# A change to a kernel

A Trainium2 kernel in raw Bass. Each change is traced through the code before it is run; then its result is given, and at the end why.

## The inputs

From the reference program:

~~~python
D_MODEL = 1024
BATCH = 1
SEQ = 512
DEPTH = 1
D_FF = 2816
MACARON_WEIGHT = 0.5
NORM_EPS = 1e-6
CONV_WIDTH = 4
MLSTM_HEADS = 4
MLSTM_HEAD_DIM = 128
MLSTM_WIDTH = MLSTM_HEADS * MLSTM_HEAD_DIM
MLSTM_CHUNK = 64
NSA_HEADS = 8
NSA_KV_GROUPS = 2
NSA_HEADS_PER_GROUP = NSA_HEADS // NSA_KV_GROUPS
NSA_HEAD_DIM = 64
NSA_WIDTH = NSA_HEADS * NSA_HEAD_DIM
NSA_KV_WIDTH = NSA_KV_GROUPS * NSA_HEAD_DIM
CMP_BLOCK = 32
CMP_STRIDE = 16
CMP_HIDDEN = 256
SEL_BLOCK = 64
N_SELECT = 16
WINDOW = 256
NSA_QUERY_BLOCK = 32
FORCE_SCORE = 1e4
NEG_BIG = -1e30
IN_SPLITS = (MLSTM_WIDTH, MLSTM_WIDTH, MLSTM_WIDTH, MLSTM_WIDTH, 2 * MLSTM_HEADS,
             NSA_WIDTH, NSA_KV_WIDTH, NSA_KV_WIDTH, NSA_KV_WIDTH, NSA_KV_WIDTH, NSA_KV_WIDTH, NSA_KV_WIDTH,
             3 * NSA_HEADS, D_MODEL, D_MODEL)
D_IN = sum(IN_SPLITS)
kernel_name = "hybrid_mlstm_nsa_macaron_block"
_drawn_inputs = setup_inputs
def setup_inputs(seed: int = 0) -> dict:
    key = jax.random.key(seed)
    ks = jax.random.split(key, 24)
    def nrm(k, shape, scale):
        return jax.random.normal(k, shape, jnp.float32) * scale
    L, D, F = DEPTH, D_MODEL, D_FF
    gate_b = jnp.concatenate([nrm(ks[10], (L, MLSTM_HEADS), 0.1),
                              jnp.linspace(3.0, 6.0, MLSTM_HEADS)[None, :] + nrm(ks[11], (L, MLSTM_HEADS), 0.1)], axis=-1)
    return {
        "x": nrm(ks[0], (BATCH, SEQ, D), 1.0),
        "c": nrm(ks[1], (BATCH, D), 1.0),
        "w_ada": nrm(ks[2], (L, D, 9 * D), D ** -0.5),
        "b_ada": nrm(ks[3], (L, 9 * D), 0.02),
        "norm_gains": 1.0 + nrm(ks[4], (L, 6, D), 0.05),
        "ffn_wg": nrm(ks[5], (L, 2, D, F), D ** -0.5),
        "ffn_wu": nrm(ks[6], (L, 2, D, F), D ** -0.5),
        "ffn_wd": nrm(ks[7], (L, 2, F, D), F ** -0.5),
        "w_in": nrm(ks[8], (L, D, D_IN), D ** -0.5),
        "mlstm_conv_w": nrm(ks[9], (L, CONV_WIDTH, 1, 2 * MLSTM_WIDTH), CONV_WIDTH ** -0.5),
        "mlstm_conv_b": nrm(ks[12], (L, 2 * MLSTM_WIDTH), 0.02),
        "mlstm_gate_b": gate_b,
        "mlstm_head_gain": 1.0 + nrm(ks[13], (L, MLSTM_WIDTH), 0.05),
        "cmp_pe": nrm(ks[14], (L, 2, CMP_BLOCK, NSA_HEAD_DIM), 0.1),
        "cmp_w1": nrm(ks[15], (L, 2, CMP_BLOCK * NSA_HEAD_DIM, CMP_HIDDEN), (CMP_BLOCK * NSA_HEAD_DIM) ** -0.5),
        "cmp_b1": nrm(ks[16], (L, 2, CMP_HIDDEN), 0.02),
        "cmp_w2": nrm(ks[17], (L, 2, CMP_HIDDEN, NSA_HEAD_DIM), CMP_HIDDEN ** -0.5),
        "cmp_b2": nrm(ks[18], (L, 2, NSA_HEAD_DIM), 0.02),
        "w_up_mlstm": nrm(ks[19], (L, MLSTM_WIDTH, D), MLSTM_WIDTH ** -0.5),
        "w_up_nsa": nrm(ks[20], (L, NSA_WIDTH, D), NSA_WIDTH ** -0.5),
        "w_out": nrm(ks[21], (L, D, D), D ** -0.5),
    }
def setup_inputs(seed=0):
    import zlib
    import numpy as np
    out = dict(_drawn_inputs(seed))
    spreads = {}
    factors = {'mlstm_conv_b': 8.0,
     'mlstm_head_gain': 3.198,
     'cmp_pe': 3.454,
     'cmp_b1': 30.289,
     'cmp_b2': 8.0}
    for name, (base, spread) in spreads.items():
        noise = np.random.default_rng([zlib.crc32(name.encode()), seed]).standard_normal(out[name].shape)
        drawn = base * np.exp(spread * noise) if base else spread * noise
        out[name] = jnp.asarray(drawn.astype(out[name].dtype))
    for name, factor in factors.items():
        out[name] = (out[name] * factor).astype(out[name].dtype)
    return out
~~~

## The kernel

This version passes the check below. Parts that the changes do not touch are left out, as marked.

~~~python
import concourse.bass as bass
from concourse import mybir
from contextlib import ExitStack
F32 = mybir.dt.float32
F32R = mybir.dt.float32r
BF16 = mybir.dt.bfloat16
ALU = mybir.AluOpType
ACT = mybir.ActivationFunctionType
AX = mybir.AxisListType
P = 128
T = 512
TT = T // P
D = 1024
DC = D // P
FF = 2816
FC = FF // P
COLS = 256
UP_ITERS = FF // COLS
DOWN_UNITS = 3
DOWN_K = (0, 8, 16, FC)
EPS_SUM = 1e-6 * D
# ... lines 22 to 27 stand in the diff
CB = 32
WINDOW = 256
GATE_N = 3 * NH
OFF_Q, OFF_K, OFF_V, OFF_O, OFF_IF = 0, 512, 1024, 1536, 2048
OFF_QN = 2056
OFF_KC, OFF_VC, OFF_KS, OFF_VS, OFF_KW, OFF_VW = (2568 + 128 * j for j in range(6))
OFF_GN, OFF_GA, OFF_GB = 3336, 3360, 4384
class Count:
    def __init__(self, sem):
        self.sem, self.n, self.off, self.mark = sem, 0, 0, 0
    def tick(self, ins):
        ins.then_inc(self.sem, 1)
        self.n += 1
        return self.n
    def wait(self, eng, n=None):
        eng.wait_ge(self.sem, (self.n if n is None else n) + self.off)
# ... lines 44 to 48 left out
class Plan:
    def __init__(self):
        self.bank_count = [0] * 8
        self.jobs = {}
# ... lines 53 to 57 left out
    def job(self, name, bank):
        assert name not in self.jobs, name
        self.jobs[name] = (bank, self.bank_count[bank], 0)
        self.bank_count[bank] += 1
    def loop_jobs(self, iters, body):
        before = list(self.bank_count)
        for name, bank in body:
            self.job(name, bank)
        step = [a - b for a, b in zip(self.bank_count, before)]
        for name, bank in body:
            self.jobs[name] = self.jobs[name][:2] + (step[bank],)
        self.bank_count = [b + s * iters for b, s in zip(before, step)]
    def unit(self, name, dmas=1):
        slot = self.raw_count % 2
# ... lines 72 to 77 left out
    def loop_units(self, iters, body):
        before, w0, r0 = list(self.landed_count), self.weight_count, self.raw_count
        for name in body:
            self.unit(name)
        step = [a - b for a, b in zip(self.landed_count, before)]
        wstep = self.weight_count - w0
        assert (self.raw_count - r0) % 2 == 0 and wstep % 2 == 0
        for name in body:
            slot, value, _ = self.raws[name]
# ... lines 87 to 92 left out
def build_layer(nc, x, c, w_ada, b_ada, norm_gains, ffn_wg, ffn_wu, ffn_wd, w_in, mlstm_conv_w, mlstm_conv_b,
                mlstm_gate_b, mlstm_head_gain, cmp_pe, cmp_w1, cmp_b1, cmp_w2, cmp_b2, w_up_mlstm, w_up_nsa,
                w_out, out):
    with ExitStack() as ctx:
        base = nc.sbuf_base + (-nc.sbuf_base) % 32
        at = [base]
        def sem(name):
            return ctx.enter_context(nc.semaphore(name))
# ... lines 101 to 115 left out
        w_hi = [place(f"w_hi{s}", [P, DC * COLS], F32R)[0] for s in range(2)]
        w_lo = [place(f"w_lo{s}", [P, DC * COLS], F32R)[0] for s in range(2)]
        ident, _ = place("ident", [P, P], F32)
        ones, _ = place("ones", [P, P], F32)
        col1, _ = place("col1", [P, 120], F32)
        col2, _ = place("col2", [P, 81], F32)
        ada, _ = place("ada", [P, 9 * DC], F32)
        eps_col, _ = place("eps_col", [P, 1], F32)
        silu_c, _ = place("silu_c", [P, DC], F32)
# ... lines 125 to 141 left out
        ada_w, e = place("ada_w", [P, DC, ADA_FIRST * COLS], F32, region)
        x_tok, e = place("x_tok", [P, TT, D], F32, e)
        ada_acc0, e = place("ada_acc0", [P, ADA_FIRST * COLS], F32, e)
# ... lines 145 to 209 left out
        cols, late = place("cols", [P, 2, TT, MH], F32, late)
# ... lines 211 to 222 left out
        hi_ready = sem("hi_ready")
        lo_ready = sem("lo_ready")
        w_used = sem("w_used")
        ada_summed = sem("ada_summed")
        consts_ready = sem("consts_ready")
# ... lines 228 to 234 stand in the diff
        sq_used = sem("sq_used")
        w_scaled = sem("w_scaled")
        u_hi_ready = sem("u_hi_ready")
        u_ready = sem("u_ready")
# ... lines 239 to 278 left out
        plan = Plan()
        def plan_norm(kind, s):
            plan.job((kind, s), 6)
            plan.job(("r", kind, s), 7)
        plan.job(("cols", 1), 0)
        plan.job(("cols", 2), 1)
# ... lines 285 to 291 stand in the diff
            return 2 * UP_ITERS + (2 * it + n // 3 if f == 0 else 4 + it)
        def plan_ffn_up(f):
            plan.unit(("g0", f))
            plan.loop_units(UP_ITERS, [("up", f), ("ada", "a"), ("gate", f), ("ada", "b")] if f == 0
                            else [("up", f), ("gate", f)])
            plan.loop_jobs(UP_ITERS, [(("g", f, 0), 0), (("g", f, 1), 1), (("u", f, 0), 2), (("u", f, 1), 3)]
                           + ([(("ada", "ab"), 7)] if f == 0 else []))
        def plan_ffn_down(f, following):
            for it in range(2):
                for n in range(6):
                    if (it, n) != (0, 0):
                        plan.unit(("d", f, it, n))
                    if has_ada(f, n):
                        plan.unit(("ada", f, it, n))
            for name, dmas in following:
                plan.unit(name, dmas)
            plan.loop_jobs(2, [(("y", f, n), n) for n in range(4)]
                           + [(("ada", f, n), 7) for n in (2, 5) if has_ada(f, n)])
        unit_end = {}
        def plan_unit(name, dmas, jobs, ends=True):
            plan.unit(name, dmas)
            for job, bank in jobs:
                plan.job(job, bank)
            unit_end[name] = jobs[-1][0] if ends else None
# ... lines 316 to 401 left out
        for cch in range(DC):
# ... lines 403 to 409 left out
        def job_start(eng, name, i=0):
            bank, k, step = plan.jobs[name]
            eng.wait_ge(bank_free[bank], k + 1 + i * step)
            return PS[:, bank, :]
        def job_end(ins, name):
            ins.then_inc(bank_full[plan.jobs[name][0]], 1)
        def job_result(eng, name, i=0):
            bank, k, step = plan.jobs[name]
            eng.wait_ge(bank_full[bank], k + 1 + i * step)
            return PS[:, bank, :]
        def job_read(ins, name):
            ins.then_inc(bank_free[plan.jobs[name][0]], 1)
        job_done = job_result
        mixer_used = 2
        def taken(eng, name, i=0, before=0):
            bank, k, step = plan.jobs[name]
            eng.wait_ge(bank_free[bank], k + 2 - before + i * step)
        def unit_landed(eng, name, i=0):
            slot, value, step = plan.raws[name]
            eng.wait_ge(raw_landed[slot], value + i * step)
            return raw[slot]
        def w_number(name, i=0):
            n, step = plan.weights[name]
            return n + 1 + i * step, n % 2
# ... lines 434 to 437 left out
        def chunk(t, j):
            return t[:, j * P:(j + 1) * P]
# ... lines 440 to 442 left out
        def _(sp):
            sp.dma_start(c_col[:], c.rearrange("b (p j) -> p (b j)", j=DC)).then_inc(c_landed, 16)
            sp.dma_start(x_tok[:], x[0].rearrange("(t p) d -> p t d", p=P)).then_inc(x_landed, 16)
            sp.dma_start(rows1[0:72, :], b_ada.rearrange("l (r n) -> (l r) n", n=P)).then_inc(rows_landed, 16)
            sp.dma_start(rows1[72:120, :], norm_gains.rearrange("l g (r n) -> (l g r) n", n=P)).then_inc(rows_landed, 16)
            sp.dma_start(rows2[0:32, :], mlstm_conv_w.rearrange("l w o (r n) -> (l w o r) n", n=P)).then_inc(rows_landed, 16)
            sp.dma_start(rows2[32:40, :], mlstm_conv_b.rearrange("l (r n) -> (l r) n", n=P)).then_inc(rows_landed, 16)
            sp.dma_start(rows2[40:44, :], mlstm_head_gain.rearrange("l (r n) -> (l r) n", n=P)).then_inc(rows_landed, 16)
            sp.dma_start(rows2[44:48, :], cmp_b1.rearrange("l k (r n) -> (l k r) n", n=P)).then_inc(rows_landed, 16)
            sp.dma_start(rows2[48:80, :], cmp_pe.rearrange("l k (r a) n -> (l k r) (a n)", a=2)).then_inc(rows_landed, 16)
# ... lines 453 to 462 stand in the diff
                if last[slot] is not None:
                    sp.wait_ge(*last[slot])
                return slot
            def load(name, pieces):
                slot = slot_empty(name)
                for dst, src in pieces:
                    sp.dma_start(raw[slot][:, dst[0]:dst[1]].rearrange("p (k n) -> p k n", n=dst[2]), src).then_inc(raw_landed[slot], 16)
                if name[0] == "ada":
                    ada_seen[0] += 1
                    last[slot] = (ada_summed, ada_seen[0])
                else:
                    last[slot] = (lo_ready, w_number(name)[0])
# ... lines 475 to 477 left out
            def dense(kn, n):
                return (0, kn * n, n)
            def ada_src(a):
                return ada_rows[:, :, bass.ds(a * COLS, COLS)]
# ... lines 482 to 489 stand in the diff
                def raw3(slot):
                    return raw[slot][:].rearrange("p (k n) -> p k n", n=COLS)
                def iteration(i, last_one):
                    sp.wait_ge(lo_ready, g_n + 2 * i - f)
                    sp.dma_start(raw3(wslot), rows_of(ffn_wu[0, f], 0, DC, i * COLS, COLS)).then_inc(raw_landed[wslot], 16)
                    if f == 0:
                        aslot = plan.raws[("ada", "a")][0]
                        sp.wait_ge(ada_summed, 2 * i + 1)
                        sp.dma_start(raw3(aslot), ada_src(ADA_FIRST + 2 * i)).then_inc(raw_landed[aslot], 16)
                        sp.wait_ge(lo_ready, g_n + 1 + 2 * i)
                    else:
                        sp.wait_ge(lo_ready, g_n + 2 * i)
                    src = rows_of(ffn_wd[0, f], DOWN_K[0], DOWN_K[1], 0, COLS) if last_one else \
                        rows_of(ffn_wg[0, f], 0, DC, i * COLS + COLS, COLS)
                    sp.dma_start(raw3(gslot), src).then_inc(raw_landed[gslot], 16)
                    if f == 0:
                        sp.wait_ge(ada_summed, 2 * i + 2)
                        sp.dma_start(raw3(aslot), ada_src(ADA_FIRST + 1 + 2 * i)).then_inc(raw_landed[aslot], 16)
                with sp.Fori(0, UP_ITERS - 1) as i:
                    iteration(i, False)
                iteration(UP_ITERS - 1, True)
                n_last = g_n + 2 * UP_ITERS
                if f == 0:
                    ada_seen[0] = 1 + 2 * UP_ITERS
# ... lines 514 to 527 left out
            def load_mixer():
# ... lines 529 to 531 left out
                def load_parts(name, n, parts):
                    slot = slot_empty(name)
                    for view, src in parts(raw[slot]):
                        sp.dma_start(view, src).then_inc(raw_landed[slot], 16)
# ... lines 536 to 553 left out
                for kv in range(2):
                    sp.dma_start(w2[:, kv, :, :], cmp_w2[0, kv].rearrange("(h p) e -> p h e", p=P)).then_inc(small_landed, 16)
                sp.dma_start(b2_row[:], cmp_b2[0, 1:2, :].broadcast_to([P, ND])).then_inc(small_landed, 16)
                for a in range(2):
                    sp.dma_start(g_bias[:, a:a + 1], mlstm_gate_b[0, a * MH:(a + 1) * MH].rearrange("(p o) -> p o", o=1)).then_inc(small_landed, 16)
# ... lines 559 to 585 left out
            for cch in range(1, DC, 2):
# ... lines 587 to 589 left out
                sp.dma_start(out3[:, :, at_], out_tok[:, :, at_]).then_inc(stored, 16)
            sp.wait_ge(stored, 16 * DC // 2)
        @block.gpsimd
        def _(pool):
# ... lines 594 to 597 left out
            step.wait(pool)
# ... lines 599 to 612 left out
            def add_to_h(adds):
                for cch in range(1, DC, 2):
                    pool.wait_ge(delta_ready, adds * DC + cch + 1)
                    pool.tensor_tensor(h[:, cch, :], h[:, cch, :], wt[1][:], ALU.add).then_inc(h_ready[1], 1)
            def ffn_y(f):
                return lambda cch: (("y", f, cch % 4), cch // 4)
            def mixer_constants():
# ... lines 620 to 622 left out
                step.wait(pool)
# ... lines 624 to 632 left out
                step.wait(pool)
                step.tick(pool.memset(add_c[:, :, 31:32], NEG))
                step.tick(pool.memset(keep_c[:, :, 31:32], 0.0))
                for n in range(HG):
                    step.wait(pool)
                    step.tick(pool.memset(bd[32 * n:32 * n + 32, n:n + 1], 1.0))
                step.wait(pool)
# ... lines 640 to 642 left out
                step.wait(pool)
                pool.sem_inc(mixer_consts, 1)
            def compression_blocks():
                pool.wait_ge(kv_moved, 64)
                for kv in range(2):
                    if kv:
                        pool.wait_ge(blk_hi_ready, kv)
                    for a in range(2):
# ... lines 651 to 653 left out
                        step.tick(pool.tensor_tensor(blk[:, 8 * a:8 * a + 8, :, 0:NCMP], src, pe, ALU.add))
                    step.wait(pool)
                    pool.sem_inc(blk_ready, 1)
                    pool.wait_ge(blk_hi_ready, kv + 1)
                    if kv:
# ... lines 659 to 664 stand in the diff
            compression_blocks()
            sum_y_squares(1, lambda cch: (("y1", cch),))
            add_to_h(1)
            sum_y_squares(2, ffn_y(1))
            add_to_h(2)
        @block.scalar
        def _(act):
            step = Count(act_step)
            def split_high(name, i=0, used=None, size=DC * COLS):
                n, slot = w_number(name, i)
                src = unit_landed(act, name, i)
                if used is not None:
                    act.wait_ge(w_used, used)
                act.activation(w_hi[slot][:, 0:size], src[:, 0:size], ACT.Copy).then_inc(hi_ready, 1)
# ... lines 679 to 684 left out
            def root(job):
                if job[0] == "pre":
                    act.wait_ge(tile_sums_ready, job[1] + 1)
                    act.activation(root_t[:], inv_t[:], ACT.Sqrt, bias=eps_col[:, 0:1]).then_inc(root_ready, 1)
                else:
                    src = job_result(act, job)
# ... lines 691 to 699 stand in the diff
            def ffn_up(f):
                with act.Fori(0, UP_ITERS) as i:
                    act.activation(warm[:], eps_col[:], ACT.Silu)
                    split_high(("up", f), i)
                    for j in range(2):
                        src = job_result(act, ("g", f, j), i)
                        taken(act, ("u", f, j), i, before=1)
                        job_read(act.activation(sq[j][:], src, ACT.Silu), ("g", f, j))
                    split_high(("gate", f), i)
                    for j in range(2):
                        taken(act, ("u", f, j), i)
                        act.activation(mid_hi[:, bass.ds(2 * i + j, 1), :], wt[j][:].rearrange("p (a t) -> p a t", a=1),
                                       ACT.Copy).then_inc(mid_hi_ready, 1)
            def take_y(job, sums, cch, y):
# ... lines 714 to 719 left out
                job_read(act.activation(sq[cch % 2][:], src, ACT.Square), job[0])
# ... lines 721 to 752 left out
            def conv_unit(n):
                split_after(("qk", n))
                for j in range(2):
                    cch = 2 * n + j
                    src = job_result(act, ("qk", cch))
                    act.activation(qkc[:, cch, :], src, ACT.Identity, bias=col2[:, 32 + cch:33 + cch],
                                   scale=col2[:, 24 + cch:25 + cch]).then_inc(conv_first, 1)
# ... lines 760 to 763 left out
            def mixer():
# ... lines 765 to 782 left out
                step.wait(act)
                step.tick(act.activation(row_t[:], row_t[:], ACT.Exp, scale=-1.0))
                step.wait(act)
# ... lines 786 to 798 left out
                act.activation(row_t[:], row_t[:], ACT.Exp, scale=-1.0).then_inc(em_ready, 1)
# ... lines 800 to 803 left out
                def head_exps(hd):
                    for j in range(TT):
                        act.wait_ge(arg_ready, hd * TT + j + 1)
                        act.activation(sq[j % 2][:, 0:T - j * P], sq[j % 2][:, 0:T - j * P], ACT.Exp,
                                       bias=cols[:, 0, j, hd:hd + 1]).then_inc(e_ready, 1)
                def head_squares(hd):
                    act.wait_ge(hm_ready, hd + 1)
                    step.wait(act)
# ... lines 812 to 856 left out
                step.wait(act)
                act.activation(ssm[:], ssm[:], ACT.Sqrt, bias=eps_m[:, 0:1], scale=1.0 / MD).then_inc(ssm_root, 1)
# ... lines 859 to 923 left out
            act.activation(silu_c[:], c_col[:], ACT.Silu).then_inc(silu_c_ready, 1)
            act.wait_ge(consts_ready, 1)
            load_table(ACT.Sqrt)
            for cch in range(DC):
                job_read(act.activation(h[:, cch, :], job_result(act, ("x", cch)), ACT.Copy), ("x", cch))
            for cch in range(DC):
                taken(act, ("x", cch))
                if cch >= 2:
                    act.wait_ge(sq_used, cch - 1)
# ... lines 933 to 938 stand in the diff
            root(("post", 0))
            pre_norm_squares(1)
            root(("pre", 1))
            modulate_high(1)
# ... lines 943 to 945 left out
            root(("pre", 2))
            modulate_high(2)
            ffn_up(1)
            ffn_down(1, 2, y_ffn, None)
            root(("post", 2))
            for cch in range(DC):
                src = job_result(act, ("out", cch))
                job_read(act.activation(out_tok[:, :, cch * P:(cch + 1) * P], src.rearrange("p (t n) -> p t n", t=TT),
                                        ACT.Copy), ("out", cch))
        @block.vector
        def _(dve):
            step = Count(dve_step)
            def split_low(name, i=0, size=DC * COLS):
                n, slot = w_number(name, i)
                dve.wait_ge(hi_ready, n)
                dve.tensor_tensor(w_lo[slot][:, 0:size], raw[plan.raws[name][0]][:, 0:size],
                                  w_hi[slot][:, 0:size].bitcast(F32), ALU.subtract).then_inc(lo_ready, 1)
            def sum_ada(name, i, number, half=0):
                acc = ada_acc[:, half, :]
                src = unit_landed(dve, name, i)
                for j in range(DC):
                    part = src[:, j * COLS:(j + 1) * COLS]
# ... lines 968 to 972 left out
                    ins.then_inc(dve_step if j < DC - 1 else ada_summed, 1)
# ... lines 974 to 977 left out
            def inverse_rms(job):
                if job[0] == "pre":
                    src = job_result(dve, job)
                    job_read(dve.tensor_tensor(rs[:].rearrange("p (t n) -> p t n", t=TT), src.rearrange("p (t n) -> p t n", t=TT),
                                               bcast(ident[:].unsqueeze(1), [P, TT, P]), ALU.mult), job)
                    taken(dve, job)
                    dve.tensor_reduce(inv_t[:], rs[:].rearrange("p (t n) -> p t n", t=TT), AX.X, ALU.add).then_inc(tile_sums_ready, 1)
                    dve.wait_ge(root_ready, job[1] + 1)
                else:
                    taken(dve, job)
                misc.tick(dve.reciprocal(inv_t[:], root_t[:]))
                misc.wait(dve)
                dve.tensor_tensor(rs[:].rearrange("p (t n) -> p t n", t=TT), bcast(ident[:].unsqueeze(1), [P, TT, P]),
                                  bcast(inv_t[:].unsqueeze(2), [P, TT, P]), ALU.mult).then_inc(diag_ready, 1)
            misc = Count(dve_misc)
            def gains(s):
                shift, scale, gate = (ada[:, (3 * s + j) * DC:(3 * s + j + 1) * DC] for j in range(3))
                pre = col1[:, 72 + 2 * s * DC:72 + (2 * s + 1) * DC]
                misc.tick(dve.scalar_tensor_tensor(gain_a[:], scale, 1.0, pre, ALU.add, ALU.mult))
                misc.wait(dve)
                misc.tick(dve.tensor_scalar(gain_a[:], gain_a[:], ROOT_D, None, ALU.mult))
                misc.wait(dve)
            def gains_post(s, weight):
                gate = ada[:, (3 * s + 2) * DC:(3 * s + 3) * DC]
# ... lines 1002 to 1012 stand in the diff
                for cch in range(DC):
                    if cch >= 2:
                        low(cch - 2)
                        dve.wait_ge(u_ready, base + cch - 1)
                    dve.scalar_tensor_tensor(wt[cch % 2][:], h[:, cch, :], gain_a[:, cch:cch + 1], r,
                                             ALU.mult, ALU.mult).then_inc(w_scaled, 1)
                low(DC - 2)
                low(DC - 1)
                dve.wait_ge(w_scaled, (s + 1) * DC)
                dve.sem_inc(bank_free[plan.jobs[("r", "pre", s)][0]], 1)
            def ffn_up(f):
                with dve.Fori(0, UP_ITERS) as i:
                    split_low(("up", f), i)
                    if f == 0:
                        sum_ada(("ada", "a"), i, 2 * i, 0)
                    split_low(("gate", f), i)
                    if f == 0:
                        sum_ada(("ada", "b"), i, 2 * i + 1, 1)
                    for j in range(2):
                        taken(dve, ("g", f, j), i)
                        src = job_result(dve, ("u", f, j), i)
                        job_read(dve.tensor_tensor(wt[j][:], src, sq[j][:], ALU.mult), ("u", f, j))
                    if f == 0:
                        take_ada(("ada", "ab"), i, 2 * i, 2)
                    for j in range(2):
                        dve.wait_ge(mid_hi_ready, (i + f * UP_ITERS) * 2 + j + 1)
                        at_ = bass.ds(2 * i + j, 1)
                        dve.tensor_tensor(mid_lo[:, at_, :], wt[j][:].rearrange("p (a t) -> p a t", a=1),
                                          mid_hi[:, at_, :].bitcast(F32), ALU.subtract).then_inc(mid_ready, 1)
# ... lines 1042 to 1056 left out
            def update_h(post, y):
                r = job_result(dve, ("r", "post", post))
                for cch in range(DC):
                    if cch >= 2:
                        h_updated(dve, post, cch - 2)
                    dve.scalar_tensor_tensor(wt[cch % 2][:], y[:, cch, :], gain_g[:, cch:cch + 1], r,
                                             ALU.mult, ALU.mult).then_inc(delta_ready, 1)
                    if cch % 2:
                        dve.wait_ge(delta_ready, post * DC + cch)
                        dve.tensor_tensor(h[:, cch - 1, :], h[:, cch - 1, :], wt[0][:], ALU.add).then_inc(h_ready[0], 1)
                dve.wait_ge(delta_ready, (post + 1) * DC)
                dve.sem_inc(bank_free[plan.jobs[("r", "post", post)][0]], 1)
# ... lines 1069 to 1072 left out
            def conv_taps(n):
                mixer_low(("qk", n))
                for tap in (2, 1, 0):
                    for j in range(2):
                        cch = 2 * n + j
                        dve.wait_ge(conv_first, cch + 1)
                        if tap < 2:
                            misc.wait(dve, misc.n - 1 if tap == 1 or j == 0 else misc.n)
# ... lines 1081 to 1089 left out
            def mixer():
# ... lines 1091 to 1104 left out
                misc.wait(dve)
                misc.tick(dve.tensor_tensor_scan(row_s[:], row_f[:], row_z[:], 0.0, ALU.add, ALU.add))
                misc.wait(dve)
                misc.tick(dve.tensor_tensor(row_i[:], row_i[:], row_s[:], ALU.subtract))
                misc.wait(dve)
                misc.tick(dve.tensor_tensor_scan(row_m[:], row_i[:], row_i[:], 0.0, ALU.max, ALU.max))
                misc.wait(dve)
                dve.tensor_tensor(row_t[:], row_s[:], row_m[:], ALU.add).then_inc(m_ready, 1)
                for n in range(1, 4):
                    conv_taps(n)
                def head_weights(hd):
# ... lines 1116 to 1132 left out
                    dve.sem_inc(bank_free[plan.jobs[("negM", hd)][0]], 1)
                def head_output(hd):
# ... lines 1135 to 1137 left out
                    misc.wait(dve)
                    misc.tick(dve.scalar_tensor_tensor(max_c[:, 0:TT], den[:, hd, :], -1.0, cols[:, 1, :, hd], ALU.mult, ALU.max))
                    misc.wait(dve)
                    misc.tick(dve.tensor_tensor(den[:, hd, :], den[:, hd, :], max_c[:, 0:TT], ALU.max))
                    misc.wait(dve)
                    misc.tick(dve.reciprocal(den[:, hd, :], den[:, hd, :]))
                    misc.wait(dve)
# ... lines 1145 to 1172 left out
                misc.wait(dve)
                for hd in range(MH):
                    h3 = hm[:, hd, :].rearrange("p (t e) -> p t e", t=TT)
                    dve.tensor_tensor(h3, h3, bcast(ssm[:, hd, :].unsqueeze(2), [P, TT, MD]), ALU.mult).then_inc(hm_normed, 1)
# ... lines 1177 to 1181 left out
                misc.wait(dve)
# ... lines 1183 to 1192 left out
                misc.wait(dve)
# ... lines 1194 to 1197 left out
                for t in range(TT):
# ... lines 1199 to 1207 left out
                    misc.wait(dve)
# ... lines 1209 to 1211 left out
                    misc.wait(dve)
                    misc.tick(dve.tensor_reduce(sum_c[:], p_c[:], AX.X, ALU.add))
                    misc.wait(dve)
                    misc.tick(dve.tensor_scalar(sum_c[:], sum_c[:], 1e-30, None, ALU.max))
                    misc.wait(dve)
                    misc.tick(dve.reciprocal(sum_c[:], sum_c[:]))
                    misc.wait(dve)
# ... lines 1219 to 1221 left out
                    misc.wait(dve)
                    dve.tensor_tensor(p_c[:], p_c[:], bcast(sum_c[:].unsqueeze(2), [P, NH, 32]), ALU.mult).then_inc(p_c_ready, 1)
# ... lines 1224 to 1253 left out
                for j in range(2):
# ... lines 1255 to 1262 left out
                    for n in range(4):
# ... lines 1264 to 1269 left out
                        dve.tensor_tensor(wt[n % 2][:], wt[n % 2][:], sig_a[:, cch, :], ALU.add).then_inc(merged, 1)
# ... lines 1271 to 1274 left out
            def group_output(s0):
# ... lines 1276 to 1280 left out
                misc.wait(dve)
                misc.tick(dve.tensor_tensor(w_sw[:], w_sw[:], sig_n[:, t, g * HG:(g + 1) * HG, 1:3], ALU.mult))
                misc.wait(dve)
                src = job_result(dve, ("o_nsa", t, g)).rearrange("p (h b e) -> p h b e", h=HG, b=2)
                ins = dve.tensor_tensor(o_tmp[:], src, bcast(w_sw[:].unsqueeze(3), [P, HG, 2, ND]), ALU.mult)
                job_read(ins, ("o_nsa", t, g))
# ... lines 1287 to 1290 left out
                for br in range(2):
                    misc.tick(dve.tensor_tensor(acc, acc, o_tmp[:, :, br, :], ALU.add))
                    misc.wait(dve)
            src = job_result(dve, ("cols", 1))
            job_read(dve.tensor_copy(col1[:], src[:, 0:120]), ("cols", 1))
# ... lines 1296 to 1320 stand in the diff
            gains_post(0, 0.5)
            gains(1)
            inverse_rms(("post", 0))
            update_h(0, y_ffn)
            inverse_rms(("pre", 1))
            modulate(1)
# ... lines 1327 to 1329 left out
            inverse_rms(("post", 1))
            update_h(1, y_mix)
            inverse_rms(("pre", 2))
            modulate(2)
            ffn_up(1)
            ffn_down(1, None)
            taken(dve, ("ada", 1, 2), 1)
            gains_post(2, 0.5)
            inverse_rms(("post", 2))
            update_h(2, y_ffn)
        @block.tensor
        def _(pe):
            def three_passes(ps, pairs):
                total = len(pairs)
                for n, (wh, wl, ah, al) in enumerate(pairs):
# ... lines 1345 to 1348 left out
            def unit_ready(name, i=0):
                n, slot = w_number(name, i)
                pe.wait_ge(lo_ready, n)
                return w_hi[slot], w_lo[slot]
            def k_pairs(unit, j, kn, ahi, alo, k0=0, first=True, width=COLS):
                wh, wl = unit
                return [(wh[:, k * width + j * P:k * width + (j + 1) * P], wl[:, k * width + j * P:k * width + (j + 1) * P],
                         ahi[:, k0 + k, :], alo[:, k0 + k, :]) for k in range(kn)]
            def token_sums(ps, squares, first, last):
                for t in range(TT):
                    ins = pe.matmul(ps[:, t:t + 1], chunk(squares, t), ones[:, 0:1], start=first and t == 0,
                                    stop=last and t == TT - 1)
                return ins
            def spread_inverse(kind, s):
                ps = job_start(pe, ("r", kind, s))
                pe.wait_ge(diag_ready, 2 * s + (kind == "post") + 1)
                job_end(pe.matmul(ps, ones[:], rs[:], start=True, stop=True), ("r", kind, s))
            def pre_norm(s):
                ps = job_start(pe, ("pre", s))
                for cch in range(DC):
                    pe.wait_ge(sq_ready, s * DC + cch + 1)
                    ins = pe.matmul(ps, ones[:], sq[cch % 2][:], start=(cch == 0), stop=(cch == DC - 1))
# ... lines 1371 to 1377 stand in the diff
                token_sums(ps, rs, True, False)
                for cch in (DC - 2, DC - 1):
                    taken(pe, *y_job(cch))
                    ins = token_sums(ps, sq[cch % 2], False, cch == DC - 1)
                job_end(ins, ("post", s))
                spread_inverse("post", s)
            def ada_columns(name, i, number, units=1):
                ps = job_start(pe, name, i)
                pe.wait_ge(ada_summed, number + 1 + units)
                for u in range(units):
                    for j in range(2):
# ... lines 1389 to 1398 stand in the diff
                        pe.matmul(ps[j], wh[:, at_], u_hi[:, k, :], start=(k == 0), stop=False)
                        pe.matmul(ps[j], wh[:, at_], u_lo[:, k, :], start=False, stop=False)
# ... lines 1401 to 1412 stand in the diff
                        ins = three_passes(ps, k_pairs(unit, j, DC, u_hi, u_lo))
# ... lines 1414 to 1419 stand in the diff
                base_n += 2 * (UP_ITERS - 1)
                with pe.Fori(0, 2) as i:
                    for n in range(6):
                        pe.wait_ge(lo_ready, base_n + 6 * i + n)
                        slot = (base_n + n - 1) % 2
                        k0, k1 = DOWN_K[n % 3], DOWN_K[n % 3 + 1]
                        for j in range(2):
                            name = ("y", f, n // 3 * 2 + j)
                            if n % 3 == 0:
                                ps = job_start(pe, name, i)
                            else:
                                ps = PS[:, plan.jobs[name][0], :]
                            for k in range(k1 - k0):
                                wh, wl = (w[slot][:, k * COLS + j * P:k * COLS + (j + 1) * P] for w in (w_hi, w_lo))
# ... lines 1434 to 1437 left out
                            if n % 3 == 2:
                                job_end(ins, name)
                        if n % 3 < 2:
                            ins.then_inc(w_used, 1)
                        if has_ada(f, n):
                            ada_columns(("ada", f, n), i, ada_number(f, i, n))
            def mixer():
                def unit(name):
# ... lines 1446 to 1576 left out
                def cmp_scores(t):
                    for g in range(NG):
                        rows = slice(g * ND, (g + 1) * ND)
# ... lines 1580 to 1606 left out
                def nsa_scores(s):
                    t, g, hh = STEPS[s]
                    rows = slice(g * ND, (g + 1) * ND)
# ... lines 1610 to 1651 left out
                for fc in range(4):
# ... lines 1653 to 1655 left out
                    job_end(ins, ("oT", fc))
# ... lines 1657 to 1664 left out
                chunks_as_they_come(unit(("wo", 0)), [("y1", 0), ("y1", 1)], 0, 2 * DC)
# ... lines 1666 to 1669 left out
            for cch in range(DC):
                ps = job_start(pe, ("x", cch))
                for t in range(TT):
                    ins = pe.transpose(ps[:, t * P:(t + 1) * P], x_tok[:, t, cch * P:(cch + 1) * P], ident[:])
                job_end(ins, ("x", cch))
            pe.wait_ge(rows_landed, 16 * 9)
            ps = job_start(pe, ("cols", 1))
            job_end(pe.transpose(ps[:, 0:120], rows1[:], ident[0:120, 0:120]), ("cols", 1))
# ... lines 1678 to 1697 stand in the diff
            for cch in range(DC):
                h_updated(pe, 2, cch)
                ps = job_start(pe, ("out", cch))
                for t in range(TT):
                    ins = pe.transpose(ps[:, t * P:(t + 1) * P], h[:, cch, t * P:(t + 1) * P], ident[:])
                job_end(ins, ("out", cch))
_INS = ['x', 'c', 'w_ada', 'b_ada', 'norm_gains', 'ffn_wg', 'ffn_wu', 'ffn_wd', 'w_in', 'mlstm_conv_w', 'mlstm_conv_b', 'mlstm_gate_b', 'mlstm_head_gain', 'cmp_pe', 'cmp_w1', 'cmp_b1', 'cmp_w2', 'cmp_b2', 'w_up_mlstm', 'w_up_nsa', 'w_out']
_OUTS = [((1, 512, 1024), 'float32')]
def kernel(**inputs):
# ... lines 1707 to 1718 left out
    for i, (shape, dtype) in enumerate(_OUTS):
# ... lines 1720 to 1725 left out
~~~

## The check

Each version is built for the chip and then run in the instruction-level simulator with its race detector on. The run must end, and the outputs must be finite and agree with the reference within bounds. A version can fail by a data race, a semaphore race, a deadlock, NaN or inf, wrong values, a read of memory that it has not written, or a refusal by the build. The simulator fills memory that was never written with NaN and refuses most reads of bytes that still belong to an earlier tile.

## Change 1, to the kernel above

~~~diff
--- before.py
+++ after.py
@@ -22,6 +22,10 @@
 ROOT_D = float(D) ** 0.5
 NEG = -1.0e30
 ADA_FIRST = 8
+SHIFT_A = slice(0, D // 2)
+SHIFT_B = slice(D // 2, D * 3 // 4)
+SHIFT_C = slice(D * 3 // 4, D)
+SCALE = slice(D, 2 * D)
 MH, MD = 4, 128
 NH, ND, NG, HG = 8, 64, 2, 4
 NCMP = 31
@@ -228,7 +232,11 @@
         rows_landed = sem("rows_landed")
         c_landed = sem("c_landed")
         x_landed = sem("x_landed")
-        ada_first_landed = [sem(f"ada_first_landed{j}") for j in range(DC)]
+        scale_landed = [sem(f"scale_landed{j}") for j in range(DC)]
+        shift_landed = [[sem(f"shift_{part}_landed{n}") for n in range(2)] for part in "ab"]
+        first_summed = sem("first_summed")
+        shift_c_scaled = sem("shift_c_scaled")
+        shift_c_summed = sem("shift_c_summed")
         silu_c_ready = sem("silu_c_ready")
         h_ready = [sem("h_even_ready"), sem("h_odd_ready")]
         sq_ready = sem("sq_ready")
@@ -285,7 +293,8 @@
         for cch in range(DC):
             plan.job(("x", cch), 2 + cch % 4)
         plan_norm("pre", 0)
-        plan.job(("ada0",), 0)
+        for part, bank in (("scale", 0), ("a", 1), ("bc", 0)):
+            plan.job(("ada0", part), bank)
         def has_ada(f, n):
             return n == 2 or (f == 0 and n == 5)
         def ada_number(f, it, n):
@@ -453,10 +462,13 @@
             sp.dma_start(rows2[80:81, 0:ND], cmp_b2[:, 0, :]).then_inc(rows_landed, 16)
             sp.dma_start(rows2[80:81, ND:P], cmp_b2[:, 0, :]).then_inc(rows_landed, 16)
             ada_rows = w_ada[0].rearrange("(p j) n -> p j n", j=DC)
-            def load_first_ada(j):
-                sp.dma_start(ada_w[:, j, :], ada_rows[:, j, 0:ADA_FIRST * COLS]).then_inc(ada_first_landed[j], 16)
-            for j in range(DC // 2):
-                load_first_ada(j)
+            for j in range(DC):
+                sp.dma_start(ada_w[:, j, SCALE], ada_rows[:, j, SCALE]).then_inc(scale_landed[j], 16)
+            def load_shift(part, cols):
+                for n in range(2):
+                    rows = slice(n * DC // 2, (n + 1) * DC // 2)
+                    sp.dma_start(ada_w[:, rows, cols], ada_rows[:, rows, cols]).then_inc(shift_landed[part][n], 16)
+            load_shift(0, SHIFT_A)
             last = {0: None, 1: None}
             def slot_empty(name):
                 slot = plan.raws[name][0]
@@ -482,8 +494,7 @@
             def load_ffn_up(f):
                 load(("g0", f), [(dense(DC, COLS), rows_of(ffn_wg[0, f], 0, DC, 0, COLS))])
                 if f == 0:
-                    for j in range(DC // 2, DC):
-                        load_first_ada(j)
+                    load_shift(1, slice(SHIFT_B.start, SHIFT_C.stop))
                 wslot = plan.raws[("up", f)][0]
                 gslot = plan.raws[("gate", f)][0]
                 g_n = w_number(("g0", f))[0]
@@ -659,6 +670,13 @@
                         job_done(pool, ("hid", 0))
                     pool.tensor_tensor(blk_lo[:], blk[:], blk_hi[:].bitcast(F32), ALU.subtract).then_inc(blk_lo_ready, 1)
                     pool.wait_ge(blk_lo_ready, kv + 1)
+            for j in range(1, DC):
+                pool.wait_ge(shift_c_scaled, j + 1)
+                first = ada_w[:, 0, SHIFT_C] if j == 1 else ada_acc0[:, SHIFT_C]
+                if j > 1:
+                    step.wait(pool)
+                ins = pool.tensor_tensor(ada_acc0[:, SHIFT_C], first, ada_w[:, j, SHIFT_C], ALU.add)
+                step.tick(ins) if j < DC - 1 else ins.then_inc(shift_c_summed, 1)
             sum_y_squares(0, ffn_y(0))
             add_to_h(0)
             mixer_constants()
@@ -691,9 +709,20 @@
                     job_read(act.activation(root_t[:], src[:, 0:TT], ACT.Sqrt, bias=eps_col[:, 0:1]), job)
             def load_table(func):
                 step.tick(act.activation(warm[:], eps_col[:], func))
+            def shift_c_products(half):
+                act.wait_ge(shift_landed[1][half], 16)
+                if half == 0:
+                    act.wait_ge(silu_c_ready, 1)
+                for j in range(half * DC // 2, (half + 1) * DC // 2):
+                    act.activation(ada_w[:, j, SHIFT_C], ada_w[:, j, SHIFT_C], ACT.Identity,
+                                   scale=silu_c[:, j:j + 1]).then_inc(shift_c_scaled, 1)
             def modulate_high(s):
                 shift = s * 3 * DC
                 for cch in range(DC):
+                    if s == 0 and cch % 4 == 0:
+                        taken(act, ("ada0", "a" if cch == 0 else "bc"))
+                    if s == 0 and cch == 2:
+                        shift_c_products(1)
                     act.wait_ge(w_scaled, s * DC + cch + 1)
                     act.activation(u_hi[:, cch, :], wt[cch % 2][:], ACT.Identity,
                                    bias=ada[:, shift + cch:shift + cch + 1]).then_inc(u_hi_ready, 1)
@@ -933,6 +962,7 @@
                 act.activation(sq[cch % 2][:], h[:, cch, :], ACT.Square).then_inc(sq_ready, 1)
             root(("pre", 0))
             split_high(("g0", 0))
+            shift_c_products(0)
             modulate_high(0)
             ffn_up(0)
             ffn_down(0, 0, y_ffn, ("qk", 0))
@@ -1002,11 +1032,13 @@
                 post = col1[:, 72 + (2 * s + 1) * DC:72 + (2 * s + 2) * DC]
                 misc.tick(dve.scalar_tensor_tensor(gain_g[:], gate, weight * ROOT_D, post, ALU.mult, ALU.mult))
                 misc.wait(dve)
-            def modulate(s):
+            def modulate(s, before_low=()):
                 shift = s * 3 * DC
                 r = job_result(dve, ("r", "pre", s))
                 base = (0, DC, 3 * DC)[s]
                 def low(cch):
+                    if cch in before_low:
+                        before_low[cch]()
                     dve.wait_ge(u_hi_ready, base + cch + 1)
                     dve.scalar_tensor_tensor(u_lo[:, cch, :], wt[cch % 2][:], ada[:, shift + cch:shift + cch + 1],
                                              u_hi[:, cch, :].bitcast(F32), ALU.add, ALU.subtract).then_inc(u_ready, 1)
@@ -1296,25 +1328,36 @@
             src = job_result(dve, ("cols", 2))
             job_read(dve.tensor_copy(col2[:], src[:, 0:81]), ("cols", 2))
             dve.wait_ge(silu_c_ready, 1)
-            for j in range(DC):
-                dve.wait_ge(ada_first_landed[j], 16)
-                if j == DC - 2:
-                    inverse_rms(("pre", 0))
-                if j == DC - 1:
-                    split_low(("g0", 0))
-                if j:
-                    misc.wait(dve)
-                    ins = dve.scalar_tensor_tensor(ada_acc0[:], ada_w[:, j, :], silu_c[:, j:j + 1], ada_acc0[:], ALU.mult, ALU.add)
-                else:
-                    ins = dve.tensor_scalar(ada_acc0[:], ada_w[:, 0, :], silu_c[:, 0:1], None, ALU.mult)
-                misc.tick(ins) if j < DC - 1 else ins.then_inc(ada_summed, 1)
-            src = job_result(dve, ("ada0",))
+            def first_sum(cols, landed, done):
+                for j in range(DC):
+                    dve.wait_ge(landed(j), 16)
+                    if j:
+                        misc.wait(dve)
+                        ins = dve.scalar_tensor_tensor(ada_acc0[:, cols], ada_w[:, j, cols], silu_c[:, j:j + 1],
+                                                       ada_acc0[:, cols], ALU.mult, ALU.add)
+                    else:
+                        ins = dve.tensor_scalar(ada_acc0[:, cols], ada_w[:, 0, cols], silu_c[:, 0:1], None, ALU.mult)
+                    misc.tick(ins) if j < DC - 1 else ins.then_inc(done, 1)
+            first_sum(SCALE, lambda j: scale_landed[j], first_summed)
+            inverse_rms(("pre", 0))
+            first_sum(SHIFT_A, lambda j: shift_landed[0][j * 2 // DC], first_summed)
+            def take_first(part, cols):
+                cols = slice(cols.start // P, cols.stop // P)
+                src = job_result(dve, ("ada0", part))
+                ins = dve.tensor_tensor(ada[:, cols], src[:, 0:cols.stop - cols.start], col1[:, cols], ALU.add)
+                job_read(ins, ("ada0", part))
+            def shift_a_and_weights():
+                take_first("a", SHIFT_A)
+                split_low(("g0", 0))
+            def shift_bc():
+                first_sum(SHIFT_B, lambda j: shift_landed[1][j * 2 // DC], ada_summed)
+                take_first("bc", slice(SHIFT_B.start, SHIFT_C.stop))
+                taken(dve, ("ada0", "bc"))
             taken(dve, ("cols", 1))
-            ins = dve.tensor_tensor(ada[:, 0:2 * ADA_FIRST], src[:, 0:2 * ADA_FIRST], col1[:, 0:2 * ADA_FIRST], ALU.add)
-            job_read(ins, ("ada0",))
-            taken(dve, ("ada0",))
+            take_first("scale", SCALE)
+            taken(dve, ("ada0", "scale"))
             gains(0)
-            modulate(0)
+            modulate(0, {0: shift_a_and_weights, 4: shift_bc})
             ffn_up(0)
             ffn_down(0, ("qk", 0))
             taken(dve, ("ada", 0, 5), 1)
@@ -1371,7 +1414,6 @@
                     if cch < DC - 1:
                         ins.then_inc(sq_used, 1)
                 job_end(ins, ("pre", s))
-                spread_inverse("pre", s)
             def post_norm(s, y_job):
                 ps = job_start(pe, ("post", s))
                 pe.wait_ge(ysum_ready, (s + 1) * (DC - 2))
@@ -1389,10 +1431,12 @@
                         ins = pe.matmul(ps[:, 2 * u + j:2 * u + j + 1], ada_acc[:, u, j * P:(j + 1) * P], ones[:, 0:1],
                                         start=True, stop=True)
                 job_end(ins, name)
-            def chunks_as_they_come(unit, jobs, i, u_base):
+            def chunks_as_they_come(unit, jobs, i, u_base, at_half=None):
                 wh, wl = unit
                 ps = [job_start(pe, job, i) for job in jobs]
                 for k in range(DC):
+                    if k == DC // 2 and at_half is not None:
+                        at_half()
                     pe.wait_ge(u_ready, u_base + k + 1)
                     for j, job in enumerate(jobs):
                         at_ = slice(k * COLS + j * P, k * COLS + (j + 1) * P)
@@ -1401,12 +1445,12 @@
                         ins = pe.matmul(ps[j], wl[:, at_], u_hi[:, k, :], start=False, stop=(k == DC - 1))
                         if k == DC - 1:
                             job_end(ins, job)
-            def ffn_up(f):
+            def ffn_up(f, at_half=None):
                 u_base = 3 * f * DC
-                with pe.Fori(0, UP_ITERS) as i:
-                    n0, slot = w_number(("g0", f))
+                n0, slot = w_number(("g0", f))
+                def iteration(i, at_half):
                     pe.wait_ge(lo_ready, n0 + 2 * i)
-                    chunks_as_they_come((w_hi[slot], w_lo[slot]), [("g", f, 0), ("g", f, 1)], i, u_base)
+                    chunks_as_they_come((w_hi[slot], w_lo[slot]), [("g", f, 0), ("g", f, 1)], i, u_base, at_half)
                     unit = unit_ready(("up", f), i)
                     for j in range(2):
                         ps = job_start(pe, ("u", f, j), i)
@@ -1414,6 +1458,10 @@
                         job_end(ins, ("u", f, j))
                     if f == 0:
                         ada_columns(("ada", "ab"), i, 2 * i, 2)
+                if at_half is not None:
+                    iteration(0, at_half)
+                with pe.Fori(0 if at_half is None else 1, UP_ITERS) as i:
+                    iteration(i, None)
             def ffn_down(f):
                 pe.wait_ge(mid_ready, (f + 1) * FC)
                 base_n, _ = w_number(("gate", f))
@@ -1678,20 +1726,31 @@
             ps = job_start(pe, ("cols", 2))
             job_end(pe.transpose(ps[:, 0:81], rows2[:], ident[0:81, 0:81]), ("cols", 2))
             pre_norm(0)
-            ps = job_start(pe, ("ada0",))
-            pe.wait_ge(ada_summed, 1)
-            for j in range(2 * ADA_FIRST):
-                ins = pe.matmul(ps[:, j:j + 1], chunk(ada_acc0, j), ones[:, 0:1], start=True, stop=True)
-            job_end(ins, ("ada0",))
+            def first_columns(part, cols):
+                ps = job_start(pe, ("ada0", part))
+                for n, j in enumerate(range(cols.start // P, cols.stop // P)):
+                    ins = pe.matmul(ps[:, n:n + 1], chunk(ada_acc0, j), ones[:, 0:1], start=True, stop=True)
+                job_end(ins, ("ada0", part))
+            pe.wait_ge(first_summed, 1)
+            first_columns("scale", SCALE)
+            spread_inverse("pre", 0)
+            pe.wait_ge(first_summed, 2)
+            first_columns("a", SHIFT_A)
+            def shift_bc():
+                pe.wait_ge(ada_summed, 1)
+                pe.wait_ge(shift_c_summed, 1)
+                first_columns("bc", slice(SHIFT_B.start, SHIFT_C.stop))
             def ffn_y(f):
                 return lambda cch: (("y", f, cch % 4), cch // 4)
-            ffn_up(0)
+            ffn_up(0, shift_bc)
             ffn_down(0)
             post_norm(0, ffn_y(0))
             pre_norm(1)
+            spread_inverse("pre", 1)
             mixer()
             post_norm(1, lambda cch: (("y1", cch),))
             pre_norm(2)
+            spread_inverse("pre", 2)
             ffn_up(1)
             ffn_down(1)
             post_norm(2, ffn_y(1))
~~~

### Trace

1. The diff, in its order.
- Constants: `SHIFT_A` 0:512, `SHIFT_B` 512:768, `SHIFT_C` 768:1024, `SCALE` 1024:2048.
- Semaphores: `ada_first_landed` goes; `scale_landed[8]`, `shift_landed[2][2]`, `first_summed`, `shift_c_scaled` and `shift_c_summed` come.
- Plan: job `("ada0",)` on bank 0 becomes `scale` (bank 0), `a` (bank 1), `bc` (bank 0).
- SP: eight SCALE loads, two SHIFT_A loads, then two loads of 512:1024 after `g0`.
- Pool: seven adds into `ada_acc0[:, SHIFT_C]`, after `compression_blocks` is defined and called.
- ACT: `shift_c_products`, in place on `ada_w[:, j, SHIFT_C]`; two `taken` waits in `modulate_high(0)`.
- DVE: `first_sum`, `take_first`, and hooks in `low(0)` and `low(4)`.
- PE: `spread_inverse` leaves `pre_norm`; `first_columns`; iteration 0 of `ffn_up(0)` is peeled with an `at_half` hook at `k == 4`.

2. Do the column slices cover the old range? SCALE is chunks 8..15, SHIFT_A 0..3, B plus C 4..7. `take_first` writes `ada[:, 8:16]`, `ada[:, 0:4]` and `ada[:, 4:8]` from PSUM columns starting at 0, and `first_columns` writes from `n = 0`. The old code covered 0:16, so coverage is complete.

3. Loads. `shift_landed[0][j * 2 // DC]` gives half 0 for j = 0..3 and half 1 for j = 4..7, matching `rows = slice(n * DC // 2, ...)`, which is 0:4 and 4:8. Each semaphore receives one DMA and waits for the full 16. The skill page on DMA says that only the full 16 means the data has landed, and one semaphore per transfer satisfies it. Closed.

4. SHIFT_C chain. ACT multiplies j = 0..3 after `shift_landed[1][0]`, and j = 4..7 at `cch == 2`. Pool at j = 1 waits `shift_c_scaled >= 2`, then reads rows 0 and 1; ACT is a strict FIFO and its increments fire on completion. At j = 2 `step.wait(pool)` follows `step.tick(ins)` of j = 1. At j = 7 the instruction increments `shift_c_summed` to 1. Pool touches only columns 768:1024 of `ada_acc0`, and DVE only 0:768 and 1024:2048, so they are disjoint. Both Pool operands are SBUF. Where the call to `compression_blocks()` sits relative to this loop matters: a call ahead of it would wait on `kv_moved`. The printed `compression_blocks()` call comes after `sum_y_squares(0, ...)`, `add_to_h(0)` and `mixer_constants()`; the new loop is at top level before those. Closed.

5. Bank counts by hand. `plan.job` stores `k = bank_count[bank]`. Bank 0: `("cols", 1)` k=0, `("ada0", "scale")` k=1, `("ada0", "bc")` k=2. `plan_ffn_up` is only defined after these inline calls, so its `(("g", f, 0), 0)` for f = 0 gets k at least 3. Bank 1: `("cols", 2)` k=0, `("ada0", "a")` k=1, `("g", 0, 1)` k at least 2. `job_start` waits `bank_free[bank] >= k + 1`; `taken` waits `k + 2`. For k=0 to start the counter must begin at 1, and each `job_read` adds one.

6. The early part of the chain. PE: `first_columns("scale")` needs `bank_free[0] >= 2`, met by the `cols 1` copy. DVE reads it and the counter becomes 3. `spread_inverse("pre", 0)` waits `diag_ready >= 1`, ticked by `inverse_rms(("pre", 0))`, which DVE reaches after the SCALE sum and before it needs any PE result for `scale`. Its own input is the `pre` job, ended by `pre_norm(0)` before `first_columns`. ACT's `root(("pre", 0))` supplies `root_ready`. No cycle here.

7. Part `a`. DVE issues the SHIFT_A sum before `take_first("scale")`, so `first_summed` reaches 2. PE writes bank 1 with `bank_free[1] >= 2` met by the `cols 2` copy. DVE scales cch 0 and 1, then in `low(0)` takes `a` (`bank_free[1]` = 3) and splits `g0`. ACT passes `taken(act, ("ada0", "a"))` (needs 3) and writes `u_hi` 0 and onward. SP has issued `load_shift(1, ...)` before its loop waits, so ACT's `shift_c_products(0)` is not starved. Closed.

8. Part `bc`. Who starts it, and when? PE calls `first_columns("bc")` only inside `shift_bc`, passed as `at_half` to `iteration(0, at_half)`. That calls `chunks_as_they_come`, whose first act is `ps = [job_start(pe, job, i) for job in jobs]`, with jobs `("g", 0, 0)` and `("g", 0, 1)`. The first waits `bank_free[0] >= 4` or more, by k at least 3 from step 5. At this point the counter is 1 (initial) + 1 (`cols 1`) + 1 (`scale`) = 3.

9. What could raise it to 4? The next bank 0 release is `job_read(ins, ("ada0", "bc"))` in DVE's `take_first("bc", ...)`. That instruction follows `job_result(dve, ("ada0", "bc"))`, a wait for `bank_full[0] >= 3`. The third increment is `job_end(ins, ("ada0", "bc"))`, behind the very wait PE stands on. The hook's place at `k == DC // 2` is later in PE's order than `job_start`. Any later bank 0 release belongs to a `g` job or beyond, also behind this PE wait.

10. The other engines then. ACT at cch 4 waits `taken(act, ("ada0", "bc"))`, that is `bank_free[0] >= 4`, and stops. DVE in `low(4)` finishes the SHIFT_B sum, incrementing `ada_summed` to 1, and stops at `bank_full[0] >= 3`. PE never reaches even k = 0. SP stops on later `lo_ready` or `ada_summed` waits. Pool finishes its seven adds and waits in `sum_y_squares`. No branch escapes.

11. Could a race be met earlier? `u_hi` is now written while parts of `ada_w` and `ada_acc0` are still live; the placements deciding an overlap are in left-out lines, so nothing is claimed. ACT's in-place product and Pool's reads are ordered by `shift_c_scaled`. DVE's `taken(dve, ("ada0", "bc"))` orders its later `ada` read. The moved `spread_inverse` for s = 1 and 2 stays right behind `pre_norm`. No printed race precedes the stall.

12. Weighing: the circular wait on bank 0 is certain on every schedule: PE needs `bc` freed before it issues `bc`. An unseen overlay under `u_hi` is only a possibility. The forecast is a hang in the first trip of `ffn_up(0)`.

Verdict before the run: it deadlocks (chance of passing: 3 in 100).

### Result

The version deadlocked.

~~~text
DeadlockException: Deadlock detected!
simulate(): machine quiescent with 7 timeline(s) still parked — deadlock:
  Core 0: DVE waits for PE, PE waits for ACT, ACT waits for DVE.
  The program has branches, so an instruction said to be still to come may never run.
  Core 0: DVE is stuck at I-1795 (TensorTensor, kernel.py:1347): bank_full0 (Sem100) is 2 and must be >= 3. PE I-3339 (Matmult, kernel.py:1732) would add 1, but comes 29 instructions after I-3305, where PE is stuck; 36 more instructions would add to it.
  Core 0: PE is stuck at I-3305 (EventSemaphore, just before kernel.py:1443): bank_free0 (Sem108) is 3 and must be >= 4. ACT I-679 (Activation, kernel.py:736) would add 1, but comes 14 instructions after I-653, where ACT is stuck; 37 more instructions would add to it.
  Core 0: ACT is stuck at I-653 (EventSemaphore, just before kernel.py:727): bank_free0 (Sem108) is 3 and must be >= 4. DVE I-1795 (TensorTensor, kernel.py:1347) would add 1, but DVE is stuck at it; 37 more instructions would add to it.
  Core 0: SP is stuck at I-7351 (FusedRegOps, just before kernel.py:515): lo_ready (Sem119) is 1 and must be >= 2. DVE I-1821 (TensorTensor, kernel.py:991) would add 1, but comes 12 instructions after I-1795, where DVE is stuck; 60 more instructions would add to it.
  Core 0: PL is stuck at I-450 (TensorCopy, kernel.py:619): bank_free0 (Sem108) is 3 and must be >= 16. ACT I-679 (Activation, kernel.py:736) would add 1, but comes 14 instructions after I-653, where ACT is stuck; 37 more instructions would add to it.
~~~

## Trying a fix

Steps 8 to 10 found this: PE's `bank_free0` is 3, not 4; ACT waits for the same 4, and DVE needs `bank_full0` 3. A repair that keeps the hook at `k == DC // 2` needs a bank outside the open `g` groups; 7 holds `r`, while bank 4's `x` jobs are finished.

~~~diff
--- before.py
+++ after.py
@@ -294,5 +294,5 @@
             plan.job(("x", cch), 2 + cch % 4)
         plan_norm("pre", 0)
-        for part, bank in (("scale", 0), ("a", 1), ("bc", 0)):
+        for part, bank in (("scale", 0), ("a", 1), ("bc", 4)):
             plan.job(("ada0", part), bank)
         def has_ada(f, n):
~~~

The first `g` job now waits for `bank_free[0]` 3, already given by `scale`. PE reaches the hook, where `bc` needs `bank_free[4]` 3 from two `x` reads; ACT and DVE then pass. Later counts come from `plan`. Bank 4 stays apart from the open sums in banks 0 and 1. Left are an unprinted overlay of `ada_w` or `ada_acc0`, and later bank 4 jobs; a pass is likelier. Chance of passing: 86 in 100.

The patched version passed the check.

The pass confirms that the later semaphore counts hold with `bc` on bank 4, and no unprinted overlay was reported; the patched version was not run on a chip. The patch cures the fault. It gives up no part of the change: the hook stays at `k == DC // 2`, and `a` may keep bank 1, since PE issues it before the first `g` job. The printed plan gives bank 4 only two `x` jobs before `bc` and keeps `ffn_up` on banks 0 to 3 and 7; the lines that call `plan_ffn_up` and plan the mixer are left out, so for those the try rests on the pass.

## Why change 1 failed

The deciding rule is the code's: `plan.job` numbers the jobs of a bank in plan order, so that order must also be the order in which PE issues them. Before the change PE ended `("ada0",)` ahead of `ffn_up(0)`, which protected bank 0.

A chip would hang too: the Trainium skill's page on debugging hangs lists unsatisfiable semaphore waits as a cause (the chip is not run).

The trace in hindsight. The forecast was right. Steps 5, 8 and 9 decided it, and "k at least 3" is exactly 3. Step 1 is false in "after `compression_blocks` is defined and called": the loop follows the definition, but the call comes after `mixer_constants()`, as step 4 says. Step 10's Pool claim rested on the left-out body of `sum_y_squares`; the message shows Pool parked on `bank_free0`, needing 16, likely there. Step 10 left SP on `lo_ready` or `ada_summed`; the message shows `lo_ready` at 1, needing 2. Step 11's doubt over the placement of `u_hi` rested on left-out lines; the patched version, which moves only the bank of `bc`, had no fault reported there in the simulator.

To carry over. When a job's matmuls move inside another job's accumulation loop, compare the planned order of each PSUM bank with the order in which PE reaches `job_start` and `job_end`. A job issued after a neighbour's `job_start` must not be numbered before it on the same bank. While the neighbour's sum is open, a later number on that bank fails too: the job's `job_start` would wait for a release that comes only after the neighbour's `job_end`. Such a job needs another bank, or must be issued and numbered before the neighbour, or after the neighbour's `job_end` if the neighbour's sum does not wait for its result.
